# A change to a kernel

A Trainium2 kernel in raw Bass. Each change is traced through the code before it is run; then its result is given, and at the end why.

## The inputs

From the reference program:

~~~python
D_MODEL = 1024
BATCH = 1
SEQ = 1024
DEPTH = 1
GRID_W = 64
CTX_LEN = 256
HEAD_DIM = 64
A_HEADS = 8
A_KV_HEADS = 2
A_WINDOW = 128
A_BLOCK = 128
B_HEADS = 8
NA_MAX_KH = 8
NA_KW = 16
NA_ROW_BLOCK = 2
A_WIDTH = A_HEADS * HEAD_DIM
A_KV_WIDTH = A_KV_HEADS * HEAD_DIM
B_WIDTH = B_HEADS * HEAD_DIM
MIX_WIDTH = A_WIDTH + B_WIDTH
IN_COLS = A_WIDTH + 2 * A_KV_WIDTH + 3 * B_WIDTH
FFN_HIDDEN = -(-8 * D_MODEL // (3 * 256)) * 256
N_MOD = 6
ROPE_BASE = 10000.0
EPS = 1e-6
CHUNK = 64
N_MIXERS = 4
GLA_HEADS = 4
GLA_DK = (D_MODEL // 2) // GLA_HEADS
GLA_DV = D_MODEL // GLA_HEADS
GLA_GATE_RANK = 16
GLA_TAU = 16.0
GLA_IN = 2 * GLA_HEADS * GLA_DK + 2 * GLA_HEADS * GLA_DV + GLA_GATE_RANK
POOL_WINDOWS = (2, 4, 8, 16)
POOL_GROUPS = len(POOL_WINDOWS)
POOL_GW = D_MODEL // POOL_GROUPS
SSD_DINNER = 2 * D_MODEL
SSD_HEADDIM = 64
SSD_HEADS = SSD_DINNER // SSD_HEADDIM
SSD_GROUPS = 4
SSD_HPG = SSD_HEADS // SSD_GROUPS
SSD_STATE = 128
SSD_CONV = 4
SB_HEADS = 16
def setup_inputs(seed=0):
    out = dict(first_inputs(seed))
    for name, value in second_inputs(seed + 1).items():
        if name != "x":
            out[name + "_2"] = value
    return out
def setup_inputs(seed=0):
    import zlib
    import numpy as np
    out = dict(_drawn_inputs(seed))
    spreads = {}
    factors = {'norm1_g': 3.813,
     'qn_a': 8.0,
     'kn_a': 8.0,
     'sink_a': 8.0,
     'qn_b': 8.0,
     'kn_b': 8.0,
     'rpb_b': 8.0,
     'on_a': 3.027,
     'on_b': 3.03,
     'ffn_norm_w_2': 4.519,
     'final_norm_w_2': 2.851,
     'gla_norm_w_2': 5.305,
     'ffn_conv_b_2': 4.504}
    for name, (base, spread) in spreads.items():
        noise = np.random.default_rng([zlib.crc32(name.encode()), seed]).standard_normal(out[name].shape)
        drawn = base * np.exp(spread * noise) if base else spread * noise
        out[name] = __import__('jax').numpy.asarray(drawn.astype(out[name].dtype))
    for name, factor in factors.items():
        out[name] = (out[name] * factor).astype(out[name].dtype)
    return out
~~~

## The kernel

This version passes the check below. Parts that the changes do not touch are left out, as marked.

~~~python
from contextlib import ExitStack
import numpy as np
import concourse.bass as bass
from concourse import mybir
F = mybir.dt.float32
R = mybir.dt.float32r
BF = mybir.dt.bfloat16
ALU = mybir.AluOpType
ACT = mybir.ActivationFunctionType
AX = mybir.AxisListType.X
KB = 1024
BIG = 1.0e30
# ... lines 13 to 21 left out
DNG = [5, 5, 4, 4, 4]
NH = 22
def slab_plan():
    plan = [("mod", m) for m in range(16)]
# ... lines 26 to 30 left out
        for kind, a in order:
# ... lines 32 to 36 left out
    plan += ffn("f1", "d1")
    plan += [("gl", 0)] + [("gk", m) for m in range(4)] + [("gv", m) for m in range(8)]
    plan += [("gq", m) for m in range(4)] + [("gr", m) for m in range(8)]
    plan += [("go", m) for m in range(8)]
    plan += ffn("f2", "d2")
    return plan
def ffn_order():
    order, done, start = [], 0, 0
    for g, n in enumerate(DNG):
        while done < min(start + n + 1, NH):
            order.append(("gu", done))
            done += 1
        order.append(("dn", g))
        start += n
    return order
def activation(*a, **k):
    return lambda e: e.activation(*a, **k)
def matmul(*a, **k):
    return lambda e: e.matmul(*a, **k)
def memset(*a, **k):
    return lambda e: e.memset(*a, **k)
def reciprocal(*a, **k):
    return lambda e: e.reciprocal(*a, **k)
def scalar_tensor_tensor(*a, **k):
    return lambda e: e.scalar_tensor_tensor(*a, **k)
def tensor_copy(*a, **k):
    return lambda e: e.tensor_copy(*a, **k)
def tensor_reduce(*a, **k):
    return lambda e: e.tensor_reduce(*a, **k)
def tensor_scalar(*a, **k):
    return lambda e: e.tensor_scalar(*a, **k)
def tensor_tensor(*a, **k):
    return lambda e: e.tensor_tensor(*a, **k)
def tensor_tensor_reduce(*a, **k):
    return lambda e: e.tensor_tensor_reduce(*a, **k)
def transpose(*a, **k):
    return lambda e: e.transpose(*a, **k)
def build(nc, T, out):
    B0 = 16512
    names = {}
    def at(name, off, shape, dt):
        return nc.alloc_sbuf_tensor_at(name, shape, dt, offset=off)
    o = B0
    cst = at("cst", o, [128, C_N], F); o += C_N * 4
    vec = at("vec", o, [128, V_N], F); o += V_N * 4
    mv = at("mv", o, [128, M_N], F); o += M_N * 4
    idb = at("idb", o, [128, 128], BF); o += 256
    mlb = at("mlb", o, [128, 128], BF); o += 256
    mrb = at("mrb", o, [128, 128], BF); o += 256
    snk = at("snk", o, [128, 16], F); o += 64
    csl = at("csl", o, [128, 16], F); o += 64
    nmx = at("nmx", o, [128, 32], F); o += 128
    den = at("den", o, [128, 32], F); o += 128
    rdn = at("rdn", o, [128, 32], F); o += 128
# ... lines 91 to 98 stand in the diff
    AH = o
    hh = at("hh", o, [128, 8, 1024], R); o += 32 * KB
    hl = at("hl", o, [128, 8, 1024], R); o += 32 * KB
    U = o
    with ExitStack() as ctx:
        sem = lambda n: ctx.enter_context(nc.semaphore(n))
        S = [ctx.enter_context(nc.psum_tensor(f"S{i}", [128, 1024], F)) for i in range(3)]
        M = [ctx.enter_context(nc.psum_tensor(f"M{i}", [128, 512], F)) for i in range(2)]
        class Queue:
            def __init__(self, name):
                self.name, self.sem, self.n, self.items, self.seen = name, sem("s_" + name), 0, [], {}
            def wait(self, *toks):
                for s, v in toks:
                    if self.seen.get(s.name, 0) < v:
                        self.seen[s.name] = v
                        self.items.append(lambda e, s=s, v=v: e.wait_ge(s, v))
            def run(self, f, *toks):
                self.wait(*toks)
                self.items.append(f)
            def op(self, f, *toks):
                self.wait(*toks)
                self.n += 1
                self.items.append(lambda e: f(e).then_inc(self.sem, 1))
                return (self.sem, self.n)
        pe, act, dve, pool, sp = (Queue(n) for n in ("pe", "act", "dve", "pool", "sp"))
        def load(s, n, dst, src, *toks):
            sp.run(lambda e: e.dma_start(dst, src).then_inc(s, 16), *toks)
            return (s, 16 * n)
        class Ring:
            def __init__(self, n):
                self.n, self.i, self.readers = n, 0, [()] * n
            def take(self):
                k = self.i % self.n
                self.i += 1
                return k, self.readers[k]
        slots = Ring(3)
        mslot = Ring(2)
        plan = slab_plan()
        s_raw = [sem(f"s_raw{i}") for i in range(3)]
# ... lines 138 to 144 stand in the diff
            if kind == "mod":
                return T["w_mod0"][m], 1024
            if kind in ("d1", "d2"):
                g = m // 8
                k0, k = sum(DNG[:g]), DNG[g]
                return T["w_" + kind][m % 8][:, 128 * k0:128 * (k0 + k)], 128 * k
# ... lines 151 to 162 stand in the diff
                return
            cur["split"] += 1
# ... lines 165 to 171 stand in the diff
            r = raw[:, j, 0:n]
            a = act.op(activation(h, r, ACT.Copy), loaded[i], *free)
            b = pool.op(tensor_tensor(l, r, h.bitcast(F), ALU.subtract), a, loaded[i], *free)
# ... lines 175 to 186 stand in the diff
            k_, w_i, wt = next_slab(kind)
            j, free = slots.take()
            pe.wait(*wt)
            pe.wait(*free)
            if ctx_act is not None:
                jc, cfree = mslot.take()
                pe.wait(*cfree)
            for k in range(kt):
                pe.wait(*toks[k])
                wk, vk = wh[:, k_, k, 0:mm], wl[:, k_, k, 0:mm]
                for n, (w, x) in enumerate(((wk, hi), (wk, lo), (vk, hi))):
                    st, en = k == 0 and n == 0, k == kt - 1 and n == 2
                    for c in range(0, width, 512):
                        last = (matmul(
                            S[j][0:mm, c:c + 512], w, x[:, k, c:c + 512], start=st, stop=en))
                        if en and c == width - 512 and ctx_act is None:
                            tok = pe.op(last)
                        else:
                            pe.run(last)
                    if ctx_act is not None:
                        cx = ctx_act[0] if n != 1 else ctx_act[1]
                        f = (matmul(
                            M[jc][0:mm, 0:256], w, cx[:, k, :], start=st, stop=en))
                        if en:
                            tok = pe.op(f)
                        else:
                            pe.run(f)
            w_free[w_i] = (tok,)
            if ctx_act is not None:
                return j, jc, tok
            return j, tok
# ... lines 218 to 225 stand in the diff
        hcl = at("hcl", U + 8 * KB, [128, 8, 256], R)
        P_QB, P_KA, P_KB, P_V = U, U + 16 * KB, U + 21 * KB, U + 41 * KB
        P_QA, P_CS = U + 66 * KB, U + 82 * KB
        P_SQ, P_RS, P_RP, P_VT = U + 90 * KB, U + 95 * KB, U + 100 * KB, U + 100 * KB
        qb = at("qb", P_QB, [128, 4, 1024], F)
        ka = at("ka", P_KA, [128, 1280], F)
        kb = at("kb", P_KB, [128, 4, 1280], F)
        vv = at("vv", P_V, [128, 10, 640], F)
        qa = at("qa", P_QA, [128, 4, 1024], F)
        cs = at("cs", P_CS, [128, 2, 1024], F)
        sq = at("sq", P_SQ, [128, 1280], F)
        rs = at("rs", P_RS, [128, 1280], F)
        rp = at("rp", P_RP, [128, 1024], F)
        vt = at("vt", P_VT, [128, 1280], F)
        xw = at("xw", P_V, [128, 8, 1280], F)
        xq = at("xq", P_KA, [128, 3, 1280], F)
        s_xw = [sem(f"s_xw{i}") for i in range(8)]
        t_xw = []
        for k in range(8):
            t_xw.append(load(s_xw[k], 1, xw[:, k, :], T["xT"][k]))
            if k in (1, 3, 5):
                load_slab()
        t_cs = load(sem("s_cs"), 1, cs[:, :, :], T["cs"])
        t_sil = act.op(activation(csl[:, :], csl[:, :], ACT.Silu), t_c)
# ... lines 250 to 259 stand in the diff
        for k in range(8):
            a, free = xqr.take()
            t = act.op(activation(xq[:, a, :], xw[:, k, :], ACT.Square), t_xw[k], *free)
            pe.wait(t, t_c)
            for c, d in ((0, S[j][:, 0:512]), (512, S[j][:, 512:1024]), (1024, M[jc][:, 0:256])):
                f = (matmul(
                    d, cst[:, C_ONE:C_ONE + 128], xq[:, a, c:c + min(512, 1280 - c)], start=k == 0, stop=k == 7))
                if c == 1024:
                    t_ms = pe.op(f)
                else:
                    pe.run(f)
            xqr.readers[a] = (t_ms,)
        act.op(activation(rs[:, 0:1024], S[j][:, :], ACT.Ln, bias=EPS), t_ms)
        t = act.op(activation(rs[:, 1024:1280], M[jc][:, 0:256], ACT.Ln, bias=EPS))
        slots.readers[j] = mslot.readers[jc] = (t,)
        t_rs = act.op(activation(rs[:, :], rs[:, :], ACT.Exp, scale=-0.5), t)
        t_xr = []
        for k in range(8):
            eng = pool if k % 2 else dve
            t_xr.append(eng.op(tensor_tensor(xw[:, k, :], xw[:, k, :], rs[:, :], ALU.mult), t_rs, t_xw[k]))
        jm, mfree = mslot.take()
        pe.wait(t_sil, *mfree)
        for m in range(16):
            while cur["split"] <= m:
                split_slab()
            for k in range(8):
                f = (matmul(
                    M[jm][:, 2 * m:2 * m + 2], raw[:, m % 3, 128 * k:128 * k + 128], csl[:, 2 * k:2 * k + 2],
                    start=k == 0, stop=k == 7))
                pe.wait(loaded[m])
                if k == 7:
                    t = pe.op(f)
                else:
                    pe.run(f)
            raw_free[m] = (t,)
            load_slab()
        at_slab["i"] = 16
        mp = M[jm][:, 0:32].rearrange("p (m c) -> p c m", c=2)
        t1 = dve.op(tensor_tensor(mv[:, M_MOD:M_MOD + 16], mp[:, 0, :], vec[:, V_BMOD:V_BMOD + 16], ALU.add), t)
        t2 = dve.op(tensor_tensor(mv[:, M_CMOD:M_CMOD + 16], mp[:, 1, :], vec[:, V_BMOD:V_BMOD + 16], ALU.add))
        mslot.readers[jm] = (t1, t2)
        t1 = dve.op(scalar_tensor_tensor(mv[:, M_G1:M_G1 + 8], mv[:, M_MOD + 8:M_MOD + 16], 1.0,
                                                     vec[:, V_N1:V_N1 + 8], ALU.add, ALU.mult), t2)
        t_g = dve.op(scalar_tensor_tensor(mv[:, M_GC:M_GC + 8], mv[:, M_CMOD + 8:M_CMOD + 16], 1.0,
                                                      vec[:, V_N1:V_N1 + 8], ALU.add, ALU.mult), t1)
        t_h = []
        for k in range(8):
            xk = xw[:, k, :]
            ta = act.op(activation(xk[:, 0:1024], xk[:, 0:1024], ACT.Identity,
                        bias=mv[:, M_MOD + k:M_MOD + k + 1], scale=mv[:, M_G1 + k:M_G1 + k + 1]), t_g, t_xr[k])
            tb = act.op(activation(xk[:, 1024:1280], xk[:, 1024:1280], ACT.Identity,
                        bias=mv[:, M_CMOD + k:M_CMOD + k + 1], scale=mv[:, M_GC + k:M_GC + k + 1]))
            dve.op(tensor_copy(hh[:, k, :], xk[:, 0:1024]), tb)
            tc_ = dve.op(tensor_copy(hch[:, k, :], xk[:, 1024:1280]))
            td = pool.op(tensor_tensor(hl[:, k, :], xk[:, 0:1024], hh[:, k, :].bitcast(F), ALU.subtract), tc_, tb)
            te = dve.op(tensor_tensor(hcl[:, k, :], xk[:, 1024:1280], hch[:, k, :].bitcast(F), ALU.subtract), tc_)
            t_h.append((te, td))
        units = [("k", ka[:, :], vec[:, V_KA:V_KA + 1], True)]
# ... lines 318 to 321 left out
        t_ready = {}
        free_sq, free_vt, free_rp = [()], [()], [()]
        st = {}
        def stage0(u):
            kind, dst, g, rope = units[u]
# ... lines 327 to 333 left out
            if kind == "v":
                d = (sq if dst % 2 else vt)[:, :]
                dve.wait(*free_vt[0], *free_rp[0], *free_sq[0])
# ... lines 337 to 346 left out
        def stage1(u):
            kind, dst, g, rope = units[u]
            j, free = slots.take()
            cx = kind != "q"
            if cx:
                jc, cfree = mslot.take()
                pe.wait(*cfree)
            pe.wait(*free)
            if kind == "v":
                pe.wait(st[u])
                src = sq if dst % 2 else vt
                for i in range(10):
                    d = S[j][:, 128 * i:128 * i + 128] if i < 8 else M[jc][:, 128 * (i - 8):128 * (i - 7)]
                    f = transpose(d, src[:, 128 * i:128 * i + 128], ID)
                    if i == 9:
                        t = pe.op(f)
                    else:
                        pe.run(f)
                if dst % 2:
                    free_sq[0] = (t,)
                else:
                    free_vt[0] = (t,)
                c = 128 * dst
                act.op(activation(vv[:, 0:8, c:c + 128], S[j][:, :].rearrange("p (a b) -> p a b", b=128), ACT.Copy), t)
                tt = act.op(activation(vv[:, 8:10, c:c + 128], M[jc][:, 0:256].rearrange("p (a b) -> p a b", b=128), ACT.Copy))
                slots.readers[j] = mslot.readers[jc] = (tt,)
                t_ready[u] = (tt,)
                return
            w = 1280 if cx else 1024
            t = act.op(activation(sq[:, 0:w], dst[:, 0:w], ACT.Square), st[u], *free_sq[0])
            pe.wait(t)
            blk = cst[:, C_BLK:C_BLK + 128]
            pe.run(matmul(S[j][:, 0:512], blk, sq[:, 0:512], start=True, stop=True))
            f = matmul(S[j][:, 512:1024], blk, sq[:, 512:1024], start=True, stop=True)
            if cx:
                pe.run(f)
                t = pe.op(matmul(M[jc][:, 0:256], blk, sq[:, 1024:1280], start=True, stop=True))
            else:
                t = pe.op(f)
            free_sq[0] = (t,)
            w = 1280 if cx else 1024
            tt = act.op(activation(rs[:, 0:1024], S[j][:, :], ACT.Ln, bias=EPS), t, *st.get("rs_free", ()))
            slots.readers[j] = (tt,)
            if cx:
                tt = act.op(activation(rs[:, 1024:1280], M[jc][:, 0:256], ACT.Ln, bias=EPS))
                mslot.readers[jc] = (tt,)
            tt = act.op(activation(rs[:, 0:w], rs[:, 0:w], ACT.Exp, scale=-0.5), tt)
            tt = dve.op(scalar_tensor_tensor(dst[:, 0:w], dst[:, 0:w], g, rs[:, 0:w], ALU.mult, ALU.mult), tt, t_qg, st[u])
            st["rs_free"] = (tt,)
            st[u, "n"] = tt
            t_ready[u] = (tt,)
        def stage2(u):
            kind, dst, g, rope = units[u]
            if not rope:
                return
            j, free = slots.take()
            pe.wait(st[u, "n"], *free)
            pm = cst[:, C_PERM:C_PERM + 128]
            pe.run(matmul(S[j][:, 0:512], pm, dst[:, 0:512], start=True, stop=True))
            t = pe.op(matmul(S[j][:, 512:1024], pm, dst[:, 512:1024], start=True, stop=True))
            ta = dve.op(tensor_tensor(rp[:, :], S[j][:, :], cs[:, 1, :], ALU.mult), t, t_cs, *free_rp[0], *free_vt[0])
            slots.readers[j] = (ta,)
            tb = pool.op(tensor_tensor(dst[:, 0:1024], dst[:, 0:1024], cs[:, 0, :], ALU.mult), t, t_cs, st[u, "n"])
            tb = pool.op(tensor_tensor(dst[:, 0:1024], dst[:, 0:1024], rp[:, :], ALU.add), ta, tb)
            free_rp[0] = (tb,)
            t_ready[u] = (tb,)
        nu = len(units)
        for s in range(nu + 2):
            if s < nu:
                stage0(s)
            if 1 <= s <= nu:
# ... lines 418 to 614 stand in the diff
                       vec[:, V_N2:V_N2 + 8], ALU.add, ALU.mult), t)
        xt = at("xt", U, [128, 8, 1024], F)
        x2 = at("x2", U + 32 * KB, [128, 1024], F)
        sqt = at("sqt", U + 36 * KB, [128, 2, 1024], F)
        rs2 = at("rs2", U + 44 * KB, [128, 1024], F)
        tt_ = at("tt_", U + 48 * KB, [128, 3, 1024], F)
        s_xt = [sem(f"s_xt{i}") for i in range(8)]
        att_done = (it["b", "o"], (pe.sem, pe.n))
# ... lines 623 to 629 stand in the diff
                t = act.op(activation(osq[:, :], buf[:, b, :], ACT.Square,
                           accum_out=oss[:, c:c + 1]), it["ab"[n], "o"], *att_done, (act.sem, act.n))
        t = act.op(activation(ors[:, :], oss[:, :], ACT.Ln, bias=EPS, scale=1.0 / 512), t)
        t_or = act.op(activation(ors[:, :], ors[:, :], ACT.Exp, scale=-0.5), t)
        t_on = []
        for n, buf in enumerate((oa, ob)):
            for b in range(8):
                eng = dve if b % 2 else pool
                t_on.append(eng.op(tensor_scalar(buf[:, b, :], buf[:, b, :],
                            ors[:, 8 * n + b:8 * n + b + 1], None, ALU.mult), t_or))
        t_h = [[] for _ in range(8)]
        for n, buf in enumerate((oa, ob)):
            for f_ in range(4):
                j, free = slots.take()
                pe.wait(*free)
                for b in range(8):
                    pe.wait(t_on[8 * n + b])
                    f = transpose(S[j][:, 128 * b:128 * b + 128],
                                                                        buf[:, b, 128 * f_:128 * f_ + 128], ID)
                    if b == 7:
                        t = pe.op(f)
                    else:
                        pe.run(f)
                k = 4 * n + f_
                g = vec[:, V_ONA + k:V_ONA + k + 1]
                ta = act.op(activation(hh[:, k, :], S[j][:, :], ACT.Copy, scale=g), t, *att_done)
                tb = dve.op(scalar_tensor_tensor(hl[:, k, :], S[j][:, :], g,
                            hh[:, k, :].bitcast(F), ALU.mult, ALU.subtract), ta, *att_done)
                slots.readers[j] = (ta, tb)
                t_h[k] = (ta, tb)
        sqr = Ring(2)
        x2s = {"tok": (), "free": ()}
        def square(k, tok, X):
            a, free = sqr.take()
            t = act.op(activation(sqt[:, a, :], X[:, k, :], ACT.Square), *tok, *free, *x2s.get("ovl", ()))
            if k == 0:
                t = pool.op(tensor_copy(x2[:, :], sqt[:, a, :]), t, *x2s["free"])
            else:
                t = pool.op(tensor_tensor(x2[:, :], x2[:, :], sqt[:, a, :], ALU.add), t, *x2s["tok"])
            sqr.readers[a] = (t,)
            x2s["tok"] = (t,)
        def rstd():
            j, free = slots.take()
            pe.wait(*free, *x2s["tok"])
            one = cst[:, C_ONE:C_ONE + 128]
            pe.run(matmul(S[j][:, 0:512], one, x2[:, 0:512], start=True, stop=True))
            t = pe.op(matmul(S[j][:, 512:1024], one, x2[:, 512:1024], start=True, stop=True))
            x2s["free"] = (t,)
            t = act.op(activation(rs2[:, :], S[j][:, :], ACT.Ln, bias=EPS), t)
            slots.readers[j] = (t,)
            return act.op(activation(rs2[:, :], rs2[:, :], ACT.Exp, scale=-0.5), t)
        ttr = Ring(3)
        def normed(G, SH, toks):
            t_rs = rstd()
            out_ = []
            for k in range(8):
# ... lines 686 to 694 left out
                ta = dve.op(tensor_copy(hh[:, k, :], y), t)
                tb = dve.op(tensor_tensor(hl[:, k, :], y, hh[:, k, :].bitcast(F), ALU.subtract), ta)
# ... lines 697 to 708 left out
        sqr.readers = [(t_or,)] * 2
# ... lines 710 to 718 left out
        def emit_hidden(j_, y, ty, r, ring_k):
            q = j_ % 6
            ta = dve.op(tensor_copy(fh[:, q, :], y), ty, *hid_free.get(j_ - 6, ()))
            tb = pool.op(tensor_tensor(fl[:, q, :], y, fh[:, q, :].bitcast(F), ALU.subtract), ty, ta)
            hid[j_] = (ta, tb)
            return tb
        def down(kind, g, gate, final):
            k0, n = sum(DNG[:g]), DNG[g]
            for m in range(8):
                k_, w_i, wt = next_slab(kind)
                j, free = slots.take()
                pe.wait(*wt, *free)
                for k in range(n):
                    q = (k0 + k) % 6
                    pe.wait(*hid[k0 + k])
# ... lines 734 to 749 left out
        sgr.readers = prr.readers = None
        sgr.readers, prr.readers = [t_h[-1]] * 2, [t_h[-1]] * 2
        x2s["ovl"] = ()
        for kind, a in ffn_order():
            if kind == "gu":
                jg, tg = gemm("f1g", 8, 128, hh, hl, t_h)
                s_, free = sgr.take()
                p_, pfree = prr.take()
# ... lines 758 to 763 left out
                tb = emit_hidden(a, pr[:, p_, :], t, None, None)
# ... lines 765 to 767 left out
        ttr.readers = [prr.readers[0] + prr.readers[1] + sgr.readers[0] + sgr.readers[1]] * 3
        s_sp = sem("s_spill")
        for k in range(8):
            t_sp = load(s_sp, k + 1, T["spill"][k], xt[:, k, :], *t_xt[k])
        act.wait(*ttr.readers[0])
# ... lines 773 to 785 left out
        t_w2 = load(sem("s_w2"), 1, wg2[0:17, :], T["w_gate2"], *ffn_done)
# ... lines 787 to 789 left out
        slots.readers[j] = (t_glr,)
        jg, free = mslot.take()
# ... lines 792 to 796 left out
        dring.readers = [dfree, dfree]
        jz, zfree = slots.take()
        zring = Ring(2)
        zring.readers = [zfree, zfree]
        pe.wait(*free)
        for i in range(8):
            z, zf = zring.take()
            Z = S[jz][:, 512 * z:512 * z + 512]
# ... lines 805 to 807 left out
            ta = act.op(activation(ge[:, a, :], Z, ACT.Abs), t, *gf, *ffn_done)
            ta = act.op(activation(ge[:, a, :], ge[:, a, :], ACT.Exp, scale=-1.0), ta)
            ta = act.op(activation(ge[:, a, :], ge[:, a, :], ACT.Ln, bias=1.0), ta)
            tb = dve.op(scalar_tensor_tensor(gz[:, a, :], Z, 0.0, ge[:, a, :], ALU.min, ALU.subtract),
# ... lines 812 to 828 left out
        mslot.readers[jg] = (t_ege,)
        slots.readers[jd] = dring.readers[0] + dring.readers[1]
        slots.readers[jz] = zring.readers[0] + zring.readers[1]
# ... lines 832 to 834 left out
        def g_fin(u):
            kind, m, a, t = u
            j, free = slots.take()
            pe.wait(t, *free)
# ... lines 839 to 874 left out
        kvr.readers = [slots.readers[2], slots.readers[2], mslot.readers[0], mslot.readers[1]]
# ... lines 876 to 882 left out
        def kv(h, c):
            b, free = kvr.take()
            pe.wait(*free, t_kd[h], t_v[2 * h], t_v[2 * h + 1])
            p0, i = 64 * (c % 2), c // 2
# ... lines 887 to 898 left out
        def oo(h, c, s, t):
            pe.wait(t, t_q[h], *o_rd[0], *o_rd[1])
# ... lines 901 to 909 left out
        def head_out(h, t):
            O = vo[:, h, :, :].rearrange("p a b -> p (a b)")
            ta = act.op(activation(O[:, 0:1024], S[0][:, :], ACT.Copy), t)
            tb = dve.op(tensor_copy(O[:, 1024:2048], S[1][:, :]), t)
# ... lines 914 to 929 left out
        slots.readers = [o_rd[0], o_rd[1], kvr.readers[0] + kvr.readers[1]]
        mslot.readers = [kvr.readers[2], kvr.readers[3]]
        def head_norm(h):
            O = vo[:, h, :, :].rearrange("p a b -> p (a b)")
            j, free = slots.take()
            pe.wait(*free)
            for d in range(2):
                t = act.op(activation(gsq[:, :], O[:, 1024 * d:1024 * d + 1024], ACT.Square),
                           *t_gn[h], *free_gsq[0], *ffn_done)
                pe.wait(t)
# ... lines 940 to 968 left out
        r_done = (pe.sem, pe.n)
        t_h = []
        for m in range(8):
            Od, t = t_o[m]
            ta = dve.op(tensor_copy(hh[:, m, :], Od), t, r_done)
            tb = pool.op(tensor_tensor(hl[:, m, :], Od, hh[:, m, :].bitcast(F), ALU.subtract), t, ta, r_done)
# ... lines 975 to 983 left out
        ttr.readers = [t_h[-1]] * 3
# ... lines 985 to 990 left out
        sqr.readers = [x2s["tok"]]
        t_z = [dve.op(memset(ub[:, i, 0:2], 0.0), *t, *x2s["tok"]) for i in range(2)]
        ubr = Ring(2)
        ubr.readers = [(t_z[1],), (t_z[1],)]
# ... lines 995 to 1008 left out
        for kind, a in ffn_order():
            if kind == "gu":
# ... lines 1011 to 1017 left out
                tb = emit_hidden(a, tv_[:, 0, :], t, None, None)
# ... lines 1019 to 1023 left out
        j, free = slots.take()
        pe.wait(*free, *x2s["tok"])
# ... lines 1026 to 1030 left out
        s_out = sem("s_out")
        for k in range(8):
            ta = dve.op(scalar_tensor_tensor(fo[:, k, :], xt[:, k, :], vec[:, V_FIN + k:V_FIN + k + 1],
                        rs3[:, :], ALU.mult, ALU.mult), t, *t_xt[k])
            t_out = load(s_out, k + 1, out[k], fo[:, k, :], ta)
        sp.wait(t_out)
# ... lines 1037 to 1039 left out
        def _(e):
# ... lines 1041 to 1043 left out
        def _(e):
# ... lines 1045 to 1047 left out
        def _(e):
# ... lines 1049 to 1051 left out
        def _(e):
# ... lines 1053 to 1055 left out
        def _(e):
# ... lines 1057 to 1080 left out
def bias_index():
    dr = np.zeros((128, 23, 64), int)
    dc = np.zeros((128, 23, 64), int)
    ok = np.zeros((128, 23, 64), bool)
    q = np.arange(128)
    qr, qc = q // 64, q % 64
    kc = np.arange(64)
    c0 = np.clip(qc - 8, 0, 48)
# ... lines 1089 to 1105 left out
def layout(i):
# ... lines 1107 to 1126 left out
    cc = np.stack([cols(i["c"][0]), cols(i["c_ctx"])], 2)
# ... lines 1128 to 1136 left out
    qa, ka, va, qb, kb, vb = np.split(w, np.cumsum([512, 128, 128, 512, 512]), axis=1)
# ... lines 1138 to 1143 left out
    dr, dc, ok = bias_index()
    A["bias"] = np.where(ok[None], i["rpb_b"][0][:, dr, dc], f(-BIG)).astype(f)
    g = i["gla_w_in_2"][0]
    q, k, vv, r, gl = np.split(g, np.cumsum([512, 512, 1024, 1024]), axis=1)
# ... lines 1148 to 1157 left out
def kernel(**inputs):
# ... lines 1159 to 1162 left out
    T = {}
    for name, a in arrays.items():
        T[name] = nc.dram_tensor(f"in_{name}", a.shape, mybir.dt.from_np(a.dtype), kind="ExternalInput").ap()
    T["spill"] = nc.dram_tensor("spill", (8, 128, 1024), F).ap()
# ... lines 1167 to 1171 left out
~~~

## The check

Each version is built for the chip and then run in the instruction-level simulator with its race detector on. The run must end, and the outputs must be finite and agree with the reference within bounds. A version can fail by a data race, a semaphore race, a deadlock, NaN or inf, wrong values, a read of memory that it has not written, or a refusal by the build. The simulator fills memory that was never written with NaN and refuses most reads of bytes that still belong to an earlier tile.

## Change 1, to the kernel above

~~~diff
--- before.py
+++ after.py
@@ -91,8 +91,9 @@
     oss = at("oss", o, [128, 16], F); o += 64
     ors = at("ors", o, [128, 16], F); o += 64
     ege = at("ege", o, [128, 4, 16], F); o += 256
-    one1 = at("one1", o, [128, 128], F); o += 512
+    dsn = at("dsn", o, [128, 32], F); o += 128
     o = (o + 31) // 32 * 32
+    A_RAW, A_W = o, o + 12 * KB
     raw = at("raw", o, [128, 3, 1024], F); o += 12 * KB
     wh = at("wh", o, [128, 2, 8, 128], R); o += 8 * KB
     wl = at("wl", o, [128, 2, 8, 128], R); o += 8 * KB
@@ -138,7 +139,7 @@
         raw_free, w_free = {}, {}
         loaded, split = {}, {}
         cur = {"load": 0, "split": 0, "w": 0}
-        extra = []
+        raw_gate, w_gate = [], []
         def src_of(kind, m):
             if kind == "raw":
                 return T["w_modT"][m], 1024
@@ -151,12 +152,12 @@
             return T["w_" + kind][m], 1024
         def load_slab():
             i = cur["load"]
-            if i >= len(plan):
+            if i >= (len(plan) if raw_gate else 34):
                 return
             cur["load"] += 1
             src, n = src_of(*plan[i])
             j = i % 3
-            loaded[i] = load(s_raw[j], i // 3 + 1, raw[:, j, 0:n], src, *(raw_free[i - 3] if i >= 3 else ()))
+            loaded[i] = load(s_raw[j], i // 3 + 1, raw[:, j, 0:n], src, *(raw_free[i - 3] if i >= 3 else ()), *raw_gate)
         def split_slab():
             i = cur["split"]
             if i >= len(plan):
@@ -165,7 +166,7 @@
             if plan[i][0] in ("mod", "raw"):
                 return
             n, j, k = src_of(*plan[i])[1], i % 3, cur["w"] % 2
-            free = w_free.get(cur["w"] - 2, ())
+            free = w_free.get(cur["w"] - 2, ()) + tuple(w_gate)
             cur["w"] += 1
             h = wh[:, k, :, :].rearrange("p a b -> p (a b)")[:, 0:n]
             l = wl[:, k, :, :].rearrange("p a b -> p (a b)")[:, 0:n]
@@ -175,12 +176,14 @@
             raw_free[i] = (a, b)
             split[i] = (k, cur["w"] - 1, (a, b))
             load_slab()
-        at_slab = {"i": 0}
+        at_slab = {"i": 0, "hold": 34}
         def next_slab(kind):
             i = at_slab["i"]
             at_slab["i"] += 1
             assert plan[i][0] == kind, (plan[i], kind)
-            while cur["split"] < min(i + 2, len(plan)):
+            if i >= at_slab["hold"]:
+                at_slab["hold"] = len(plan)
+            while cur["split"] < min(i + 2, at_slab["hold"]):
                 split_slab()
             return split[i]
         def gemm(kind, kt, mm, hi, lo, toks, width=1024, ctx_act=None):
@@ -218,8 +221,7 @@
         s_c = sem("s_c")
         load(s_c, 1, cst[:, :], T["cst"])
         load(s_c, 2, vec[:, :], T["vec"])
-        load(s_c, 3, csl[:, :], T["cc"])
-        t_c = load(s_c, 4, snk[0:1, 0:8], T["sink"])
+        t_c = load(s_c, 3, csl[:, :], T["cc"])
         ID = cst[:, C_ID:C_ID + 128]
         EPS = cst[:, C_EPS:C_EPS + 1]
         hch = at("hch", U, [128, 8, 256], R)
@@ -250,10 +252,8 @@
         t_idb = act.op(activation(idb[:, :], ID, ACT.Copy))
         act.op(activation(mlb[:, :], cst[:, C_ML:C_ML + 128], ACT.Copy))
         t_msk = act.op(activation(mrb[:, :], cst[:, C_MR:C_MR + 128], ACT.Copy))
-        t_snk = act.op(activation(snk[0:1, 8:16], snk[0:1, 0:8], ACT.Copy, scale=-1.0))
         dve.op(tensor_scalar(mv[:, M_QA:M_QA + 1], vec[:, V_QA:V_QA + 1], -0.125, None, ALU.mult), t_c)
         t_qg = dve.op(tensor_scalar(mv[:, M_QB:M_QB + 1], vec[:, V_QB:V_QB + 1], -0.125, None, ALU.mult))
-        t_one = dve.op(memset(one1[:, :], 1.0))
         xqr = Ring(3)
         j, _ = slots.take()
         jc, _ = mslot.take()
@@ -418,197 +418,251 @@
                 stage1(s - 1)
             if s >= 2:
                 stage2(s - 2)
-        P_HL = AH + 32 * KB
-        pp = at("pp", P_HL, [128, 2, 840], F)
-        pt = at("pt", P_HL + 7 * KB, [128, 2, 7, 128], F)
-        bt = at("bt", P_HL + 15 * KB, [128, 2, 1472], F)
-        cb = at("cb", AH, [128, 1024], F)
-        mr = at("mr", AH + 4 * KB, [128, 2, 1024], F)
+        pp = at("pp", AH, [128, 3, 832], F)
+        pth = at("pth", AH + 10 * KB, [128, 2, 7, 128], R)
+        ptl = at("ptl", AH + 17 * KB, [128, 2, 7, 128], R)
+        qh = at("qh", AH + 24 * KB, [128, 2, 1024], R)
+        ql = at("ql", AH + 32 * KB, [128, 2, 1024], R)
+        kh = at("kh", AH + 40 * KB, [128, 2, 1280], R)
+        kl = at("kl", AH + 50 * KB, [128, 2, 1280], R)
+        ohl = at("ohl", AH + 60 * KB, [128, 2, 4, 64], F)
+        vh = at("vh", U + 98 * KB, [128, 2, 10, 128], R)
+        bt = at("bt", A_RAW, [128, 2, 1472], F)
+        cb = at("cb", A_W, [128, 1024], F)
+        mr = at("mr", A_W + 4 * KB, [128, 3, 1024], F)
         oa = at("oa", P_CS, [128, 8, 512], F)
         ob = at("ob", P_QA, [128, 8, 512], F)
-        t_cb = load(sem("s_cb"), 1, cb[:, :], T["c_row"].to_broadcast([128, 1024]), st[nu - 1])
+        p1 = (st[nu - 1], *st["rs_free"], *free_sq[0], *free_vt[0], *free_rp[0])
+        t_cb = load(sem("s_cb"), 1, cb[:, :], T["c_row"].to_broadcast([128, 1024]), *p1)
+        t_sk = load(sem("s_sk"), 1, snk[:, 0:8], T["sink"].to_broadcast([128, 8]))
         t_cbs = act.op(activation(cb[:, :], cb[:, :], ACT.Silu), t_cb)
-        s_mr = [sem("s_mr0"), sem("s_mr1")]
-        mr_free = {}
-        t_mods = []
+        t_snk = act.op(activation(snk[:, 8:16], snk[:, 0:8], ACT.Copy, scale=-1.0), t_sk)
+        s_mr = [sem(f"s_mr{i}") for i in range(3)]
+        mr_free, t_mods = {}, []
+        def mod_load(n):
+            if n < 32:
+                st["mr", n] = load(s_mr[n % 3], n // 3 + 1, mr[:, n % 3, :], T["w_modT"][n], *p1,
+                                   *mr_free.get(n - 3, ()))
         def mod_col(n):
-            def ld(n):
-                return load(s_mr[n % 2], n // 2 + 1, mr[:, n % 2, :], T["w_modT"][n], st[nu - 1], *mr_free.get(n - 2, ()))
-            if n == 0:
-                st["mr", 0], st["mr", 1] = ld(0), ld(1)
-            t = dve.op(tensor_tensor_reduce(mr[:, n % 2, :], mr[:, n % 2, :], cb[:, :], 1.0, 0.0,
+            t = dve.op(tensor_tensor_reduce(mr[:, n % 3, :], mr[:, n % 3, :], cb[:, :], 1.0, 0.0,
                        ALU.mult, ALU.add, mv[:, M_RAW + 16 + n:M_RAW + 17 + n]), st["mr", n], t_cbs)
             mr_free[n] = (t,)
             t_mods.append(t)
-            if n + 2 < 32:
-                st["mr", n + 2] = ld(n + 2)
+            mod_load(n + 3)
         s_bt = [sem("s_bt0"), sem("s_bt1")]
-        bt_free = {}
-        t_bt = {}
+        bt_free, t_bt = {}, {}
         def bias_table(h):
-            t = load(s_bt[h % 2], h // 2 + 1, bt[:, h % 2, :], T["bias"][h], st[nu - 1], *bt_free.get(h - 2, ()))
-            t_bt[h] = t
+            t_bt[h] = load(s_bt[h % 2], h // 2 + 1, bt[:, h % 2, :], T["bias"][h], *p1, *bt_free.get(h - 2, ()))
         def bias_neg(h):
             t_bt[h] = act.op(activation(bt[:, h % 2, :], bt[:, h % 2, :], ACT.Copy, scale=-1.0), t_bt[h])
-        items = []
-        for h in range(8):
-            for b in range(8):
-                lo_ = max(b - 1, 0)
-                hi_ = min(b + 1, 7)
-                items.append(("a", h, b, 128 * lo_, 128 * (hi_ - lo_ + 1)))
+        heads = []
+        for p in range(4):
+            heads += [("a", p, p), ("a", p + 4, p)]
+        for p in range(4):
+            heads += [("b", 2 * p, p + 4), ("b", 2 * p + 1, p + 4)]
         start = [0, 0, 0, 128, 256, 384, 512, 512]
         size = [512, 512, 576, 576, 576, 576, 512, 512]
         bcol = [6 * 64, 4 * 64, 896, 896, 896, 896, 2 * 64, 0]
-        for h in range(8):
+        items = []
+        for n, (kind, h, p) in enumerate(heads):
             for b in range(8):
-                items.append(("b", h, b, start[b], size[b]))
-        srd, ptr = Ring(2), Ring(3)
+                if kind == "a":
+                    b0, b1 = max(b - 1, 0), min(b + 1, 7)
+                    items.append((n, kind, h, p, b, 128 * b0, 128 * (b1 - b0 + 1)))
+                else:
+                    items.append((n, kind, h, p, b, start[b], size[b]))
+        srd, ptr, pring, ptring = Ring(2), Ring(2), Ring(3), Ring(2)
         srd.readers = [slots.readers[0], slots.readers[1]]
-        banks = [S[2][:, 0:512], S[2][:, 512:1024], M[0][:, :]]
-        ptr.readers = [slots.readers[2], slots.readers[2], mslot.readers[0]]
-        o_free = [mslot.readers[1]]
-        pring, ptring = Ring(2), Ring(2)
-        av_last = {}
+        banks = [S[2][:, 0:512], S[2][:, 512:1024]]
+        ptr.readers = [slots.readers[2], slots.readers[2]]
+        o_free = [mslot.readers[0], mslot.readers[1]]
         it = {}
+        q_rd, k_rd, v_rd, t_qk, t_vh = {}, {}, {}, {}, {}
+        def k_slot(p):
+            return 0 if p < 4 else (p - 3) % 2
+        def prep_pair(p):
+            s_, free = p % 2, q_rd.get(p - 2, ())
+            q, u = (qa[:, p, :], 10 + p) if p < 4 else (qb[:, p - 4, :], 10 + p)
+            ta = dve.op(tensor_copy(qh[:, s_, :], q), *t_ready[u], *p1, *free)
+            tb = pool.op(tensor_tensor(ql[:, s_, :], q, qh[:, s_, :].bitcast(F), ALU.subtract), ta, *t_ready[u], *p1, *free)
+            toks = (ta, tb)
+            if p == 0 or p >= 4:
+                z = k_slot(p)
+                k, u = (ka[:, :], 0) if p == 0 else (kb[:, p - 4, :], p - 3)
+                free = k_rd.get(z, ())
+                ta = dve.op(tensor_copy(kh[:, z, :], k), *t_ready[u], *p1, *free)
+                tb = pool.op(tensor_tensor(kl[:, z, :], k, kh[:, z, :].bitcast(F), ALU.subtract), ta, *t_ready[u], *p1, *free)
+                st["kt", p] = (ta, tb)
+            else:
+                st["kt", p] = st["kt", 0]
+            t_qk[p] = toks + st["kt", p]
+        def prep_v(n):
+            z = n % 2
+            c = 64 * n if n < 2 else 128 + 64 * (n - 8)
+            u = 5 if n < 2 else 6 + (n - 8) // 2
+            free = v_rd.get(z, ())
+            v = vv[:, :, c:c + 64]
+            h_, l_ = vh[:, z, :, 0:64], vh[:, z, :, 64:128]
+            ta = dve.op(tensor_copy(h_, v), *t_ready[u], *p1, *free)
+            tb = pool.op(tensor_tensor(l_, v, h_.bitcast(F), ALU.subtract), ta, *t_ready[u], *p1, *free)
+            t_vh[z, n >= 8] = (ta, tb)
         def qk(i):
-            kind, h, b, k0, L = items[i]
+            n, kind, h, p, b, k0, L = items[i]
             s_, free = srd.take()
             D = S[s_]
+            p0 = 64 * (n % 2)
+            z = k_slot(p)
+            Q = [x[p0:p0 + 64, p % 2, 128 * b:128 * b + 128] for x in (qh, ql)]
+            K = [x[p0:p0 + 64, z, :] for x in (kh, kl)]
+            pe.wait(*t_qk[p], t_msk, *free)
+            w = 256 + L
+            parts = [(0, 256, 1024, None)]
+            n1 = min(256, L)
             if kind == "a":
-                p0 = 64 * (h // 4)
-                q = qa[p0:p0 + 64, h % 4, 128 * b:128 * b + 128]
-                kk = ka[p0:p0 + 64, :]
-                pe.wait(*t_ready[0], *t_ready[10 + h % 4], t_msk, t_snk, t_one)
+                m = (256, mlb) if b > 0 else (384, mrb)
+                parts.append((256, 256 + n1, k0, m))
+                if L > 256:
+                    parts.append((512, w, k0 + 256, (512, mrb)))
             else:
-                p0 = 64 * (h % 2)
-                q = qb[p0:p0 + 64, h // 2, 128 * b:128 * b + 128]
-                kk = kb[p0:p0 + 64, h // 2, :]
-                pe.wait(*t_ready[1 + h // 2], *t_ready[14 + h // 2])
-            pe.wait(*free)
-            n1 = min(256, L)
-            pe.run(matmul(D[:, 0:256], q, kk[:, 1024:1280], start=True, stop=True))
-            left = kind == "a" and b > 0
-            f = matmul(D[:, 256:256 + n1], q, kk[:, k0:k0 + n1], start=True,
-                                   stop=not (left or (kind == "a" and b == 0)))
-            pe.run(f)
-            if left:
-                pe.run(matmul(D[:, 256:384], idb[:, :], mlb[:, :], start=False, stop=True))
-            elif kind == "a":
-                pe.run(matmul(D[:, 384:512], idb[:, :], mrb[:, :], start=False, stop=True))
-            if L > 256:
-                f = matmul(D[:, 512:256 + L], q, kk[:, k0 + 256:k0 + L], start=True, stop=kind == "b")
-                if kind == "b":
-                    t = pe.op(f)
-                else:
-                    pe.run(f)
-                    pe.run(matmul(D[:, 512:640], idb[:, :], mrb[:, :], start=False, stop=True))
-            w = 256 + L
+                parts += [(256, 512, k0, None), (512, w, k0 + 256, None)]
+            for c0, c1, kc, m in parts:
+                for x, (a_, b_) in enumerate(((0, 0), (0, 1), (1, 0))):
+                    f = matmul(D[:, c0:c1], Q[a_], K[b_][:, kc:kc + c1 - c0], start=x == 0, stop=x == 2 and m is None)
+                    if c1 == w and x == 2 and m is None:
+                        t = pe.op(f)
+                    else:
+                        pe.run(f)
+                if m is not None:
+                    f = matmul(D[:, m[0]:m[0] + 128], idb[:, :], m[1][:, :], start=False, stop=True)
+                    if c1 == w:
+                        t = pe.op(f)
+                    else:
+                        pe.run(f)
+            q_rd[p] = (t,)
+            k_rd[z] = (t,)
+            col = b + 8 * (n % 4)
+            nm = nmx[:, col:col + 1]
+            old = it.get(("col", col), ())
             if kind == "a":
-                t = pe.op(matmul(D[:, w:w + 1], one1[0:1, :], snk[0:1, 8 + h:9 + h], start=True, stop=True))
-                w += 1
-            col = b + 8 * (h % 2) + 16 * (kind == "b")
-            nm = nmx[:, col:col + 1]
-            if kind == "a":
-                t = dve.op(tensor_reduce(nm, D[:, 0:w], AX, ALU.min), t, *it.get("nm", {}).get(col, ()))
+                t = dve.op(tensor_reduce(nm, D[:, 0:w], AX, ALU.min), t, *old)
+                t = dve.op(tensor_scalar(nm, nm, snk[:, 8 + h:9 + h], None, ALU.min), t, t_snk)
             else:
                 bc = bcol[b]
-                t = dve.op(tensor_reduce(nm, D[:, 0:256], AX, ALU.min), t, *it.get("nm", {}).get(col, ()))
+                t = dve.op(tensor_reduce(nm, D[:, 0:256], AX, ALU.min), t, *old)
                 t = dve.op(tensor_tensor_reduce(D[:, 256:w], D[:, 256:w], bt[:, h % 2, bc:bc + L], 1.0, nm,
                            ALU.add, ALU.min, nm), t, t_bt[h])
                 bt_free[h] = (t,)
             pk, pfree = pring.take()
             t = act.op(activation(pp[:, pk, 0:w], D[:, 0:w], ACT.Exp, bias=nm, scale=-1.0,
-                       accum_out=den[:, col:col + 1]), t, *pfree, *it.get("den", {}).get(col, ()))
-            it.setdefault("nm", {})[col] = (t,)
+                       accum_out=den[:, col:col + 1]), t, *pfree, *old)
             srd.readers[s_] = (t,)
             it[i] = (pk, t)
         def tr(i):
-            kind, h, b, k0, L = items[i]
+            n, kind, h, p, b, k0, L = items[i]
             pk, t = it[i]
             pe.wait(t)
-            n = (256 + L + 127) // 128
+            nt = (256 + L + 127) // 128
             tk, tfree = ptring.take()
             toks = []
             for half in range(2):
-                tiles = list(range(4 * half, min(4 * half + 4, n)))
+                tiles = list(range(4 * half, min(4 * half + 4, nt)))
                 if not tiles:
                     continue
                 bk, free = ptr.take()
                 pe.wait(*free)
-                full = [x for x in tiles if 128 * x + 128 <= 256 + L]
                 for x in tiles:
                     kw = min(128, 256 + L - 128 * x)
-                    f = (transpose(
-                        banks[bk][0:kw, 128 * (x - 4 * half):128 * (x - 4 * half) + 128], pp[:, pk, 128 * x:128 * x + kw], ID))
+                    f = transpose(banks[bk][0:kw, 128 * (x - 4 * half):128 * (x - 4 * half) + 128],
+                                  pp[:, pk, 128 * x:128 * x + kw], ID)
                     if x == tiles[-1]:
                         tp = pe.op(f)
                     else:
                         pe.run(f)
                 pring.readers[pk] = (tp,)
-                m = len(full)
-                if m:
-                    src = banks[bk][:, 0:128 * m]
-                    dst = pt[:, tk, 4 * half:4 * half + m, :].rearrange("p a b -> p (a b)")
-                    if half == 0:
-                        te = act.op(activation(dst, src, ACT.Copy), tp, *tfree)
-                    else:
-                        te = dve.op(tensor_copy(dst, src), tp, *tfree)
-                    toks.append(te)
+                m = len([x for x in tiles if 128 * x + 128 <= 256 + L])
+                parts = [(128, 0, m)] if m else []
                 if m < len(tiles):
-                    te = dve.op(tensor_copy(pt[0:64, tk, 4 * half + m, :],
-                                banks[bk][0:64, 128 * m:128 * m + 128]), tp, *tfree)
-                    toks.append(te)
-                ptr.readers[bk] = (te,)
-            it[i, "t"] = (tk, toks, n)
+                    parts.append((64, m, m + 1))
+                for np_, x0, x1 in parts:
+                    src = banks[bk][0:np_, 128 * x0:128 * x1]
+                    H, Lo = (y[0:np_, tk, 4 * half + x0:4 * half + x1, :].rearrange("p a b -> p (a b)") for y in (pth, ptl))
+                    ta = act.op(activation(H, src, ACT.Copy), tp, *tfree)
+                    tb = dve.op(tensor_tensor(Lo, src, H.bitcast(F), ALU.subtract), tp, ta, *tfree)
+                    toks += [ta, tb]
+                ptr.readers[bk] = (ta, tb)
+            it[i, "t"] = (tk, toks, nt)
         def av(i):
-            kind, h, b, k0, L = items[i]
-            tk, toks, n = it[i, "t"]
+            n, kind, h, p, b, k0, L = items[i]
+            tk, toks, nt = it[i, "t"]
+            ok = b // 4
             pe.wait(*toks)
-            if b == 0:
-                pe.wait(*o_free[0])
-                if kind == "a":
-                    pe.wait(*t_ready[5])
-                else:
-                    pe.wait(*t_ready[6 + h // 2])
-            vc = 64 * (h // 4) if kind == "a" else 128 + 64 * h
-            tiles = [8, 9] + [k0 // 128 + x for x in range(n - 2)]
+            if b % 4 == 0:
+                pe.wait(*o_free[ok], *t_vh[n % 2, kind == "b"])
+            tiles = [8, 9] + [k0 // 128 + x for x in range(nt - 2)]
+            O = M[ok][:, 128 * (b % 4):128 * (b % 4) + 128]
             for x, v in enumerate(tiles):
                 kw = min(128, 256 + L - 128 * x)
-                f = (matmul(M[1][:, 64 * b:64 * b + 64], pt[0:kw, tk, x, :],
-                     vv[0:kw, v, vc:vc + 64], start=x == 0, stop=x == n - 1))
-                if x == n - 1:
+                V = vh[0:kw, n % 2, v, :]
+                pe.run(matmul(O, pth[0:kw, tk, x, :], V, start=x == 0, stop=False))
+                f = matmul(O, ptl[0:kw, tk, x, :], V, start=False, stop=x == nt - 1)
+                if x == nt - 1:
                     t = pe.op(f)
                 else:
                     pe.run(f)
             ptring.readers[tk] = (t,)
-            if b == 7:
-                c = 8 * (h % 2) + 16 * (kind == "b")
-                dst = (oa if kind == "a" else ob)[:, :, 64 * h:64 * h + 64]
-                r = dve.op(reciprocal(rdn[:, c:c + 8], den[:, c:c + 8]), it[i][1], *it.get(("rd", c), ()))
-                it.setdefault("den", {}).update({c + x: (r,) for x in range(8)})
-                t = dve.op(tensor_tensor(dst, M[1][:, :].rearrange("p (a b) -> p a b", b=64),
-                           rdn[:, c:c + 8].unsqueeze(2).to_broadcast([128, 8, 64]), ALU.mult), t, r)
-                it["rd", c] = (t,)
-                o_free[0] = (t,)
-                it[kind, "o"] = t
+            v_rd[n % 2] = (t,)
+            if b % 4 == 3:
+                c = 8 * (n % 4) + 4 * ok
+                dst = (oa if kind == "a" else ob)[:, 4 * ok:4 * ok + 4, 64 * h:64 * h + 64]
+                dc = den[:, c:c + 4]
+                if kind == "a":
+                    te = act.op(activation(dsn[:, c:c + 4], nmx[:, c:c + 4], ACT.Exp, bias=snk[:, h:h + 1]), it[i][1], t_sk)
+                    te = dve.op(tensor_tensor(dc, dc, dsn[:, c:c + 4], ALU.add), te)
+                else:
+                    te = it[i][1]
+                r = dve.op(reciprocal(rdn[:, c:c + 4], dc), te)
+                R4 = rdn[:, c:c + 4].unsqueeze(2).to_broadcast([128, 4, 64])
+                O4 = M[ok][:, :].rearrange("p (a b) -> p a b", b=128)
+                ta = dve.op(tensor_tensor(dst, O4[:, :, 0:64], R4, ALU.mult), t, r, *p1)
+                tb = dve.op(tensor_tensor(ohl[:, ok, :, :], O4[:, :, 64:128], R4, ALU.mult), *it.get(("ohl", ok), ()))
+                o_free[ok] = (tb,)
+                tb = pool.op(tensor_tensor(dst, dst, ohl[:, ok, :, :], ALU.add), ta, tb)
+                it["ohl", ok] = (tb,)
+                for x in range(4):
+                    it["col", c + x] = (r,)
+                it[kind, "o"] = tb
         bias_table(0)
         bias_table(1)
+        for n in range(3):
+            mod_load(n)
+        prep_pair(0)
+        prep_v(0)
+        prep_v(1)
         NI = len(items)
-        mods = 0
         for i in range(NI + 2):
             if i < NI:
-                if items[i][0] == "b" and items[i][2] == 0:
-                    bias_neg(items[i][1])
+                n, kind, h, p, b = items[i][:5]
+                if kind == "b" and b == 0:
+                    bias_neg(h)
                 qk(i)
-                if items[i][0] == "b" and items[i][2] == 7 and items[i][1] + 2 < 8:
-                    bias_table(items[i][1] + 2)
+                if b == 7 and kind == "b" and h + 2 < 8:
+                    bias_table(h + 2)
+                if n % 2 == 0 and b == 4 and p < 7:
+                    prep_pair(p + 1)
+                if b == 4 and 7 <= n < 15:
+                    prep_v(n + 1)
+            if 1 <= i <= NI:
+                tr(i - 1)
             if i >= 2:
                 av(i - 2)
-            if 1 <= i <= NI:
-                tr(i - 1)
-            if i % 4 == 2 and mods < 32:
-                mod_col(mods)
-                mods += 1
+            if i % 4 == 2:
+                mod_col(i // 4)
+            if i == NI - 1:
+                raw_extra = bt_free[6] + bt_free[7]
+        raw_gate.extend(raw_extra)
+        w_gate.extend([t_mods[-1], t_cbs])
+        for _ in range(3):
+            load_slab()
         t = dve.op(tensor_tensor(mv[:, M_MOD + 16:M_MOD + 48], mv[:, M_RAW + 16:M_RAW + 48],
                    vec[:, V_BMOD + 16:V_BMOD + 48], ALU.add), t_mods[-1])
         t_mod = dve.op(scalar_tensor_tensor(mv[:, M_G2:M_G2 + 8], mv[:, M_MOD + 32:M_MOD + 40], 1.0,
@@ -623,7 +677,7 @@
         t_xt = [(load(s_xt[k], 1, xt[:, k, :], T["xT"][k][:, 0:1024], *att_done),) for k in range(8)]
         osq = at("osq", U + 32 * KB, [128, 512], F)
         slots.readers = [srd.readers[0], srd.readers[1], ptr.readers[0] + ptr.readers[1]]
-        mslot.readers = [ptr.readers[2], o_free[0]]
+        mslot.readers = [o_free[0], o_free[1]]
         for n, buf in enumerate((oa, ob)):
             for b in range(8):
                 c = 8 * n + b
~~~

### Trace

1. The hunks, in order.
   - `one1` goes and `dsn` [128,32] comes. `A_RAW` and `A_W` name the offsets of `raw` and of `wh`/`wl`.
   - `load_slab` stops at slab 34 until `raw_gate` is filled. `split_slab` adds `w_gate`. `next_slab` adds `hold`.
   - The sink load leaves `s_c`, so `t_c` is count 3. The early `t_snk` and `t_one` go.
   - The attention block is rewritten: new SBUF views over `hh`/`hl`, `raw`, `wh`/`wl` and U+98 KB; a hi/lo split of Q, K, V and P; banks `S[2]` (two) and `M[0]`, `M[1]`; semaphores `s_mr0..2` and `s_sk`.
   - `mslot.readers` is taken from `o_free`.

2. Views in bytes. `pp` is 3*832*4 = 9984, below 10 KB. `pth` and `ptl` are 7168 each (AH+10, AH+17 KB). `qh` and `ql` are 8 KB each, to AH+40. `kh` and `kl` are 10 KB each, to AH+60. `ohl` is 2 KB, to AH+62, inside 64 KB. `bt` is 11776 in the 12288 of `raw`. `cb` plus `mr` is 4+12 = 16 KB, exactly `wh`+`wl`. `oa` ends at U+98 KB, where `vh` starts.

3. Total space. 16512, plus 1792 of small tables, plus 28672, plus 65536, plus 110592 gives 223104 bytes. That leaves 6272 below 229376 for `cst`, `vec` and `mv`. `C_N`, `V_N` and `M_N` stand in left-out lines, so the total cannot be formed and no refusal is shown.

4. Do the new views overwrite live phase-1 data? `p1` holds `st[nu-1]`, `rs_free`, `free_sq`, `free_vt` and `free_rp`. The last gemm follows both split operations through `wt`, so readers of `raw`, `wh`, `hh` and `hl` are done. `vh` covers `rs`, `rp` and `vt`, whose last readers are the other members. `prep_pair` and `prep_v` wait on `*p1`. This closes.

5. Slab supply. The plan has 16 mod slabs and 18 units, so 34. Loading stands at 19 after the mod loop, and the splits bring it to 34. With `hold` 34 none beyond 33 is split. `raw_gate` gets `bt_free[6] + bt_free[7]` at i = 127, after the last `qk`; three loads then issue 34, 35 and 36 with `raw_free[31..33]` present. `w_gate` holds the last `mr` and `cb` reader. There is no cycle.

6. Mod rows: i = 2, 6, ..., 126 gives n = 0..31. Loads 0, 1, 2 come first, then n+3 after `mr_free[n]`; semaphore n%3 counts n//3+1. In-order waits hold.

7. Heads. Pair p holds n = 2p and 2p+1. For kind a these are h = p and p+4, base partition 64*(n%2), matching KV group h//4. For kind b, h = n-8. `prep_pair(p+1)` at n = 2p, b = 4 waits `q_rd[p-1]`. K slots run 0 for p < 4, then 1, 0, 1, 0, each with `k_rd`. `prep_v(8)` at i = 60 takes `v_rd[0]` from item 55, whose `av` came at i = 57. `prep_v(9)` at i = 68 takes item 63, done at 65. Closed.

8. `qk` widths. Kind a: b = 0 has w = 512 and mask at 384; b = 3 has w = 640, masks at 256 and 512; b = 7 has w = 512, mask at 256. Kind b: w is 768 or 832. Every path gives exactly one `pe.op`. Groups in one bank open one after another, so a later `start` clears only finished groups' bits.

9. Sink. `D` holds negated scores, so `nm` is minus the maximum, then min with -sink. `dsn` = exp(nmx + sink) is added to `den` before the reciprocal. `snk` is loaded to 128 partitions, and `t_sk`/`t_snk` guard it. Column reuse at n+4 waits for `r`, which follows the `dsn` read of `nmx`. Closed.

10. Rings. `pring` has three slots; at item i the reader is item i-3, transposed in iteration i-2. `ptring` slot of item i-1 was last read by `av(i-3)`, emitted in iteration i-1. Both are set before use.

11. `av`. P_hi and P_lo times [V_hi|V_lo] gives 128 columns, four blocks per bank. `M[ok]` is refilled only after `o_free[ok]`, the second DVE read. The Pool add follows `ta` and `tb`, and `ohl` reuse waits for it. Numerically complete.

12. Evacuation in `tr`: are the ScalarE and VectorE reads of one transpose bank always ordered? For L = 576, w = 832 and nt = 7. Half 1 has tiles 4, 5, 6 with `kw` = 64 for tile 6, so m = 2 and `parts` = [(128,0,2),(64,2,3)].
   - First part: `ta` on ScalarE reads columns 0:256 of the bank, then `tb` on VectorE reads them after `ta`.
   - Second part: `ta = act.op(activation(H, src, ACT.Copy), tp, *tfree)` reads columns 256:384, partitions 0 to 63, of the same bank. Its tokens are the PE transpose and `tfree`. Nothing names the first part's `tb`.

13. Can another line order that pair? ScalarE's queue holds the first `ta` directly followed by the second. The first `tb` waits only for the first `ta`. `ptr.readers[bk]` guards PE alone. So when the first `ta` completes, VectorE's read and ScalarE's second read are both released. The removed block gave both half-1 copies to VectorE, which ordered them in one queue.

14. Does read against read matter? The Trainium skill's page on PSUM says that two different engines on one bank and 32-partition quadrant raise a collision even when both only read, and at disjoint columns; readers then mostly get wrong data. Quadrants 0 and 1 are shared here. It occurs at b = 2..5 of every kind-b head, first at item 66.

15. Remaining places. `att_done` holds the last Pool add and the PE count, covering `ohl`, `pp` and `pth` before `hh` is rewritten. `slots.readers` and `mslot.readers` cover all banks. `s_c` at 48 needs all three loads.

16. Weighing. The slot, gate and arithmetic changes close. The unordered ScalarE and VectorE reads of one `S[2]` bank in the 64-row tail are the one fault found, repeated 32 times. The remaining doubt is whether the check counts two reads as a bank conflict; the byte total is a lesser doubt. The forecast is a PSUM bank conflict.

Verdict before the run: it fails with a data race (chance of passing: 42 in 100).

### Result

The version failed with a data race.

~~~text
PsumBankConflict: PSUM bank conflict (core 0): DVE READ(S2) and the earlier Activation READ(S2) both use PSUM bank 5, partitions 0-31, and nothing orders them: the earlier instruction is Activation instruction #309 and engine DVE is only synchronized with Activation instructions through #308.
Prior Instruction I-15676 : ACT Activation out=[dt.float32r@pth_84_set+768:[[1792, 64], [1, 128]]] in=[dt.float32@S2_set+768:[[1024, 64], [1, 128]], 0, 1, 0] func=ActivationFunctionType.Copy  update:S[s_act]++1
Current Instruction I-18260 : DVE TensorTensor wait:S[s_act]>=308 out=[dt.float32r@ptl_85_set+512:[[1792, 128], [1, 256]]] in=[dt.float32@S2_set+512:[[1024, 128], [1, 256]], dt.float32@pth_84_set+512:[[1792, 128], [1, 256]]] op=AluOpType.subtract  update:S[s_dve]++1
~~~

## Trying a fix

Steps 12 to 14 found this fault. Activation #309 reads S2+768 on 64 partitions, the second part; the DVE subtract reads S2+512 on 128 and waits for 308 only, the first `ta`. The second `ta` needs the first part's `tb`.

~~~diff
--- before.py
+++ after.py
@@ -584,10 +584,12 @@
                 if m < len(tiles):
                     parts.append((64, m, m + 1))
+                prev = ()
                 for np_, x0, x1 in parts:
                     src = banks[bk][0:np_, 128 * x0:128 * x1]
                     H, Lo = (y[0:np_, tk, 4 * half + x0:4 * half + x1, :].rearrange("p a b -> p (a b)") for y in (pth, ptl))
-                    ta = act.op(activation(H, src, ACT.Copy), tp, *tfree)
+                    ta = act.op(activation(H, src, ACT.Copy), tp, *tfree, *prev)
                     tb = dve.op(tensor_tensor(Lo, src, H.bitcast(F), ALU.subtract), tp, ta, *tfree)
                     toks += [ta, tb]
+                    prev = (tb,)
                 ptr.readers[bk] = (ta, tb)
             it[i, "t"] = (tk, toks, nt)
~~~

ScalarE's tail read now waits for VectorE's subtract on the same bank, so the four reads alternate in a chain. The subtract waits only for tokens emitted earlier, so no cycle arises, and no tile or semaphore is added. The one-part halves are unchanged. The score banks and `M[ok]` already have ordered readers. The main risk is a second fault that this one hid, in the head hand-overs, the slab gates or left-out lines. Chance of passing: 77 in 100.

The patched version passed the check.

The run confirms the added order: with `prev`, the tail's `ta` waits for the first part's `tb`, and no second fault shows. The patched version was not run on a chip. The patch cures the fault, and adds order only in halves with two parts, where the bank rule requires it. It gives up the overlap of the tail's ScalarE copy with that subtract, and keeps the whole change. No other printed place needs mending.

## Why change 1 failed

The deciding rule is in the message and also in the Trainium skill's page on PSUM: two engines may not access one bank and 32-partition quadrant at the same time, even when both read. That page reports error 1004 and mostly wrong read data, so on a chip the kernel could read wrong data if the reads overlap; this kernel was not run on a chip. Before the change, half 1 had one reading engine, VectorE, whose queue kept its two copies apart.

The trace in hindsight. Steps 12 to 14 decided it, and they hold. The counts hold too: `b` = 2..5 in eight kind-b heads gives 32 places, the first at item 66.

One detail in step 5 is false: "`raw_gate` gets `bt_free[6] + bt_free[7]` at i = 127". Only `raw_extra` is set there; `raw_gate.extend(raw_extra)` runs after the loop, whose last i is 129. The conclusion stands.

Step 3 could not form the total because `C_N`, `V_N` and `M_N` are left out. Step 5's 18 units rest on partly left-out lines, though the unit indices used in `prep_pair` and `prep_v` support them.

The results settle both doubts of step 16: the checker counts two reads as a bank conflict, and the build found space. The pass of the patched version agrees with the steps that found the slots, gates and rings closed.

When a PSUM bank's evacuation is split into several parts that share a 32-partition quadrant, each read by ScalarE and then VectorE, check that the next part's ScalarE read and the previous part's VectorE read are ordered, one way or the other, because disjoint columns of one bank and quadrant still collide.
